# A change to a kernel

A Trainium2 kernel in raw Bass. Each change is traced through the code before it is run; then its result is given, and at the end why.

## The inputs

From the reference program:

~~~python
D_MODEL = 1024
BATCH = 1
SEQ = 256
DEPTH = 1
DEC_BATCH = 8
DEC_SEQ = 4
PAST_LEN = 2048
PAGE_SIZE = 128
GDN_HEADS = 4
GDN_DK = 128
GDN_DV = 128
GDN_CONV = 4
GDN_CHUNK = 64
GDN_QK = GDN_HEADS * GDN_DK
GDN_V = GDN_HEADS * GDN_DV
GDN_CONV_CH = 2 * GDN_QK + GDN_V
MOBA_HEADS = 8
MOBA_HD = 64
MOBA_BLOCK = 256
MOBA_TOPK = 3
Q_BLOCK = 32
MOBA_W = MOBA_HEADS * MOBA_HD
MIX_W = GDN_V + MOBA_W
IN_W = GDN_CONV_CH + 2 * GDN_HEADS + GDN_V + 3 * MOBA_W
D_FF = ((8 * D_MODEL // 3) + 127) // 128 * 128
N_MOD = 9
EPS = 1e-6
kernel_name = "hymba_gdn_moba_macaron_adaln_step"
_drawn_inputs = setup_inputs
def setup_inputs(seed: int = 0) -> dict:
    key = jax.random.key(seed)
    ks = jax.random.split(key, 24)
    f32 = jnp.float32
    def nrm(k, shape, s=1.0):
        return jax.random.normal(k, shape, f32) * s
    n_pages = PAST_LEN // PAGE_SIZE
    n_phys = (5 * DEC_BATCH * n_pages + 3) // 4
    perm = jax.random.permutation(ks[6], n_phys)
    page_table = perm[: DEC_BATCH * n_pages].reshape(DEC_BATCH, n_pages).astype(jnp.int32)
    dt = jnp.exp(jax.random.uniform(ks[16], (DEPTH, GDN_HEADS), f32, math.log(1e-3), math.log(1e-1)))
    return {
        "x_prompt": nrm(ks[0], (BATCH, SEQ, D_MODEL)),
        "x_sample": nrm(ks[1], (DEC_BATCH, DEC_SEQ, D_MODEL)),
        "c_prompt": nrm(ks[2], (BATCH, D_MODEL)),
        "c_sample": nrm(ks[3], (DEC_BATCH, D_MODEL)),
        "cache_k": nrm(ks[4], (DEPTH, n_phys, PAGE_SIZE, MOBA_HEADS, MOBA_HD)),
        "cache_v": nrm(ks[5], (DEPTH, n_phys, PAGE_SIZE, MOBA_HEADS, MOBA_HD)),
        "page_table": page_table,
        "state_gdn": nrm(ks[7], (DEPTH, DEC_BATCH, GDN_HEADS, GDN_DK, GDN_DV), 0.5),
        "state_conv": nrm(ks[8], (DEPTH, DEC_BATCH, GDN_CONV - 1, GDN_CONV_CH)),
        "w_ada": nrm(ks[9], (DEPTH, D_MODEL, N_MOD * D_MODEL), 0.5 * D_MODEL ** -0.5),
        "b_ada": nrm(ks[10], (DEPTH, N_MOD * D_MODEL), 0.1),
        "norm_w": 1.0 + nrm(ks[11], (DEPTH, 3, D_MODEL), 0.05),
        "ffn_up": nrm(ks[12], (DEPTH, 2, D_MODEL, 2 * D_FF), D_MODEL ** -0.5),
        "ffn_down": nrm(ks[13], (DEPTH, 2, D_FF, D_MODEL), D_FF ** -0.5),
        "w_in": nrm(ks[14], (DEPTH, D_MODEL, IN_W), D_MODEL ** -0.5),
        "conv_w": nrm(ks[17], (DEPTH, GDN_CONV, GDN_CONV_CH), GDN_CONV ** -0.5),
        "a_log": jnp.log(jax.random.uniform(ks[15], (DEPTH, GDN_HEADS), f32, 1.0, 16.0)),
        "dt_bias": dt + jnp.log(-jnp.expm1(-dt)),
        "gdn_norm_w": 1.0 + nrm(ks[18], (DEPTH, GDN_DV), 0.05),
        "w_out": nrm(ks[19], (DEPTH, MIX_W, D_MODEL), MIX_W ** -0.5),
        "final_norm_w": 1.0 + nrm(ks[20], (D_MODEL,), 0.05),
    }
def setup_inputs(seed=0):
    import zlib
    import numpy as np
    out = dict(_drawn_inputs(seed))
    spreads = {}
    factors = {'gdn_norm_w': 7.336}
    for name, (base, spread) in spreads.items():
        noise = np.random.default_rng([zlib.crc32(name.encode()), seed]).standard_normal(out[name].shape)
        drawn = base * np.exp(spread * noise) if base else spread * noise
        out[name] = jnp.asarray(drawn.astype(out[name].dtype))
    for name, factor in factors.items():
        out[name] = (out[name] * factor).astype(out[name].dtype)
    return out
~~~

## The kernel

This version passes the check below. Parts that the changes do not touch are left out, as marked.

~~~python
from contextlib import ExitStack
import numpy as np
# ... lines 3 to 8 stand in the diff
AX_X = mybir.AxisListType.X
P = 128
D = 1024
KD = D // P
SEQ = 256
NB = 8
NT = 4
NS = NB * NT
TOK = SEQ + NS
F = 2816
FC = F // P
NMOD = 9
NR = 1 + NB
HG = 4
# ... lines 23 to 33 left out
BLK = 256
# ... lines 35 to 38 left out
RING = 4
KVR = 8
KU = 12
PHASE = NB * NBLK
UP_TILES = FC // 2
ADA_FIRST = 4
ADA_TILES = NMOD * D // 512
def const_layout():
# ... lines 47 to 49 left out
    at, out = 0, {}
# ... lines 51 to 54 left out
def make_consts():
# ... lines 56 to 79 left out
    own = np.zeros((P, 2, 32))
# ... lines 81 to 91 left out
    put("bdm", ((i % NS) // NT)[:, None] == np.arange(NB)[None, :])
    return c
def build_program(nc, a, o):
    lay, cwidth = const_layout()
    with ExitStack() as ctx:
        def sb(name, shape, dt=F32):
            return ctx.enter_context(nc.sbuf_tensor(name, shape, dt))
# ... lines 99 to 104 stand in the diff
        def shaped(v, *shape):
            n = int(np.prod(shape))
            v = v[:, 0:n]
            if len(shape) == 2:
                v = v.rearrange("p (a b) -> p a b", a=shape[0])
            if len(shape) == 3:
                v = v.rearrange("p (a b c) -> p a b c", a=shape[0], b=shape[1])
            return v
        def carver(flat):
            at = [0]
            def take(*shape):
                n = int(np.prod(shape))
                assert at[0] + n <= flat.shape[1], (at, n)
                v = shaped(flat[:, at[0]:at[0] + n], *shape)
# ... lines 119 to 131 stand in the diff
        coef = sb("coef", [P, KD, NR])
        gate = sb("gate", [P, KD, NR])
        samp = sb("samp", [P, 2, NB, NT])
        pvec = sb("pvec", [P, 153])
        eps = sb("eps", [P, 1])
        cT = sb("cT", [P, KD, 32])
        adaf = sb("adasb", [P, 1024])
# ... lines 139 to 148 stand in the diff
        cin = pro(D)
        csil = pro(D)
        prow = pro(P)
        crow = pro(P)
        srow = pro(CC * P)
        reg = carver(region)
# ... lines 155 to 192 left out
        sq8 = shaped(wflat[:, SQ_AT:SQ_AT + 8 * TOK], 8, TOK)
        RS = shaped(wflat[:, RS_AT:RS_AT + 8 * TOK], 8, TOK)
        WQ = gd(HG * NB, 8)
        VN, WT, NTl = X, Pv, gR
        VX = shaped(QK.rearrange("p a b -> p (a b)"), NB, P)
        QD = shaped(DT.rearrange("p a b -> p (a b)"), NPROB, P)
        sqg = shaped(QK.rearrange("p a b -> p (a b)"), 8, TOK)
        dead = const[:, lay["biasS"][0]:lay["biasS"][1]]
# ... lines 201 to 208 stand in the diff
        GB = gsm(6, 8)
        G9 = gsm(NPROB)
        B9 = gsm(NPROB)
        cum = gsm(18)
        ecum = gsm(18)
        bek = gsm(NPROB)
        at_ = carver(region)
        S = at_(2, PAST)
        ktb = shaped(wflat[:, 8964:8964 + 2048], 2, 2, 512)
# ... lines 218 to 252 left out
        s_w = [sem(f"s_w{i}_landed") for i in range(RING)]
        s_adamm = sem("s_ada_psum")
        s_adaev = sem("s_ada_copied")
        s_adaT = sem("s_ada_transposed")
# ... lines 257 to 259 left out
        s_sq = sem("s_squares")
        s_ss = sem("s_sumsq_psum")
        s_ln = sem("s_ln")
        s_rstd = sem("s_rstd")
# ... lines 264 to 269 stand in the diff
        s_hid = sem("s_hidden")
        s_dpart = sem("s_down_tile_read")
        s_sub = sem("s_sublayer_psum")
        s_dve = sem("s_dve_chain")
# ... lines 274 to 296 left out
        s_out = sem("s_outputs")
# ... lines 298 to 355 left out
        LOOP = len(tiles)
        for i in range(5):
            tiles += [("up", 0, 1 + 2 * i), ("ada", 6 + 2 * i), ("up", 0, 2 + 2 * i), ("ada", 7 + 2 * i)]
        tiles += [("down", 0, 0, 0), ("ada", 16), ("down", 0, 0, 1), ("ada", 17), ("down", 0, 0, 2)]
        tiles += [("down", 0, 1, t) for t in range(3)]
        tiles += [("in", j) for j in range(7)]
        tiles += [("up", 1, j) for j in range(UP_TILES)]
        tiles += [("down", 1, g, t) for g in range(2) for t in range(3)]
        number = {t: n for n, t in enumerate(tiles)}
        def released(t):
            if t[0] == "ada":
                return s_adamm, t[1] + 1
            if t[0] == "up":
                return s_up, FC * t[1] + 2 * t[2] + 2
            if t[0] == "down":
                if t[3] < 2:
# ... lines 372 to 377 stand in the diff
                j = t[2] if j is None else j
                return [(w[:, :, 256 * g:256 * g + 256], wup[t[1]][:, :, g, bass.ds(j * 256, 256)]) for g in range(2)]
            if t[0] == "ada":
                j = t[1] if j is None else j
                return [(w[:, 4 * k:4 * k + 4, :], wada[:, 4 * k:4 * k + 4, bass.ds(j * 512, 512)]) for k in range(2)]
            if t[0] == "down":
                n = min(8, FC - 8 * t[3]) // 2
# ... lines 385 to 388 left out
        def k_unit(n, x):
            slot = n % 3
# ... lines 391 to 393 left out
        def v_page(q, x):
            at = 4 * v_quad(q) + x
# ... lines 396 to 415 left out
        def page(eng, table, dst, which, landed):
            p = eng.value_load(ptab[0:1, bass.ds(table, 1)], min_val=0, max_val=NPHYS - 1)
            eng.dma_start(dst, cache[which][bass.ds(p, 1), :, :].rearrange("a p n -> (a p) n")).then_inc(landed, 16)
# ... lines 419 to 439 left out
        def _(sp):
            sp.dma_start(const[:, 0:lay["tri"][0]], a["consts"][:, 0:lay["tri"][0]]).then_inc(s_cst, 16)
            def load(n):
                t = tiles[n]
                if n >= RING:
                    sp.wait_ge(*released(tiles[n - RING]))
                for dst, src in halves(t, n % RING):
                    sp.dma_start(dst, src).then_inc(s_w[n % RING], 16)
            load(0)
            sp.wait_ge(s_par, 16 * 6)
            for n in range(1, LOOP + 4):
                load(n)
            sp.dma_start(const[:, lay["tri"][0]:cwidth], a["consts"][:, lay["tri"][0]:cwidth]).then_inc(s_cst2, 16)
            with sp.Fori(1, 5) as i:
                for k in range(4):
                    kind, slot = ("up", "ada", "up", "ada")[k], (LOOP + k) % RING
                    if kind == "up":
                        j = i * 2 + 1 + k // 2
                        sp.wait_ge(s_up, j * 2 - 2)
                        t = ("up", 0, 0)
                    else:
                        j = i * 2 + 6 + k // 2
                        sp.wait_ge(s_adamm, j - 1)
                        t = ("ada", 0)
                    for dst, src in halves(t, slot, j):
                        sp.dma_start(dst, src).then_inc(s_w[slot], 16)
            first_in = number[("in", 0)]
# ... lines 467 to 475 stand in the diff
            stream_rest(sp, 0)
            for g in range(2):
                sp.wait_ge(s_PV, 30 + 2 * g)
                for k in range(2):
                    sp.dma_start(wo[g][:, 4 * k:4 * k + 4, :], wout[:, 4 * k:4 * k + 4, 512 * g:512 * g + 512]).then_inc(s_wo[g], 16)
            sp.wait_ge(s_gdn, 1)
            sp.wait_ge(s_okv, 16 * 7)
            for n in range(first_in + 7, len(tiles)):
                load(n)
        @block.gpsimd
        def _(pool):
            pool.dma_start(xin[:, 0:2, :], a["x_prompt"][0].rearrange("(t p) d -> p t d", p=P)).then_inc(s_x, 16)
            pool.dma_start(xin[0:NS, 2, :], a["x_sample"].rearrange("b t d -> (b t) d")).then_inc(s_x, 16)
# ... lines 489 to 491 left out
            def square(ni):
                for c in range(KD):
                    pool.wait_ge(s_h, KD * ni + c + 1)
                    nc.gpsimd.tensor_tensor(xs[:, c, :], h[:, c, :], h[:, c, :], ALU.mult).then_inc(s_sq, 1)
            square(0)
# ... lines 497 to 505 stand in the diff
            pool.wait_ge(s_kvd, 3)
            for name, buf in (("k", ktok), ("v", vtok)):
                pool.dma_start(o[name + "_prompt"][0, 0].rearrange("(t p) h d -> p t (h d)", p=P), buf[:, 0:2, :]).then_inc(s_okv, 16)
                pool.dma_start(o[name + "_sample"][0].rearrange("b t h d -> (b t) (h d)"), buf[0:NS, 2, :]).then_inc(s_okv, 16)
# ... lines 510 to 515 left out
            pool.wait_ge(*copied(("up", 7)))
            for hh in range(HG):
                pool.dma_start(o["gdn_sample"][0, :, hh].rearrange("b k v -> k b v"), st[hh]).then_inc(s_out, 16)
# ... lines 519 to 521 left out
            pool.dma_start(o["y_prompt"][0].rearrange("(t p) n -> p t n", p=P), ytok[:, 0:2, :]).then_inc(s_out, 16)
            pool.dma_start(o["y_sample"].rearrange("b t n -> (b t) n"), ytok[0:NS, 2, :]).then_inc(s_out, 16)
            pool.wait_ge(s_out, 16 * 6)
# ... lines 525 to 539 left out
        def _(pe):
            def T(out, in_, n):
                return nc.tensor.transpose(out, in_, ident[0:n, 0:n])
            def landed(n):
                pe.wait_ge(s_w[n % RING], 32 * (n // RING + 1))
# ... lines 545 to 549 left out
            def ada_mm(j, slot, wait, bank=None):
                pe.wait_ge(*wait)
                if not isinstance(j, int) or j >= 2:
                    pe.wait_ge(s_adaev, j - 1)
# ... lines 554 to 557 left out
                m.then_inc(s_adamm, 1)
# ... lines 559 to 561 left out
            def ada_T(j, odd, bank=None):
                pe.wait_ge(s_adaev, j + 1)
                if not isinstance(j, int) or j >= 2:
                    pe.wait_ge(s_modr, j - 1)
# ... lines 566 to 582 stand in the diff
                    pe.wait_ge(s_hs, ni + 1)
                pe.wait_ge(s_hn, KD * ni + k + 1)
            def sumsq(ni):
                for k in range(KD):
                    pe.wait_ge(s_sq, KD * ni + k + 1)
                    m = nc.tensor.matmul(ps[sum_bank(ni)][:, 0:TOK], ones, xs[:, k, :], start=(k == 0), stop=(k == KD - 1))
                m.then_inc(s_ss, 1)
            def down(l):
# ... lines 591 to 605 stand in the diff
                            m.then_inc(s_dpart, 1)
                        if l == 0 and g == 0 and t == 0:
                            ada_mm(16, *tile(("ada", 16)), bank=0)
                        elif l == 0 and g == 0 and t == 1:
                            ada_T(16, 0, bank=2)
                            ada_mm(17, *tile(("ada", 17)), bank=1)
                        elif l == 0 and g == 0:
                            ada_T(17, 1, bank=3)
                            pe.wait_ge(s_modr, ADA_TILES)
            def tile(t):
                n = number[t]
                return n % RING, (s_w[n % RING], 32 * (n // RING + 1))
            def features():
# ... lines 619 to 625 left out
                for c in range(KD):
                    if c >= 4:
                        pe.wait_ge(s_h, c - 3)
                    for t in range(3):
                        n = P if t < 2 else NS
# ... lines 631 to 633 left out
            for j in range(ADA_FIRST):
                ada_mm(j, *tile(("ada", j)))
                if j == 0:
                    features()
                if j:
# ... lines 639 to 652 stand in the diff
                    ada_mm(i * 2 + 6 + k, slot, (s_w[slot], i * 32 + 32 * ((LOOP + 1 + 2 * k) // RING + 1)))
            ada_T(15, 1)
            pe.wait_ge(s_modr, 15)
            down(0)
# ... lines 657 to 673 left out
            for i in range(6):
                src = sc8[0:8, 2 * (i // 3), :]
                spread = gE[0:8, i // 3, :]
# ... lines 677 to 706 left out
            def attention(s):
                if s < HM:
# ... lines 709 to 712 left out
                    mm(ps[5][:, P:3 * P], mqT[r:r + HD, c, P:SEQ], mkT[r:r + HD, c, 0:SEQ], start=True, stop=True).then_inc(s_sc, 1)
# ... lines 714 to 723 left out
                if 2 <= s < HM + 2:
# ... lines 725 to 733 left out
                    mm(out[:, P:SEQ], vtok[:, 1, x * HD:(x + 1) * HD], psT[:, x % 2, SEQ:3 * P], start=False, stop=True).then_inc(s_pav, 1)
# ... lines 735 to 762 left out
            def values(n):
# ... lines 764 to 781 left out
                for y in range(2):
                    q = 2 * n + y
                    for half in range(2):
                        pe.wait_ge(s_vq[half][v_quad(q)], 32 * (q // 4 + 1))
# ... lines 786 to 836 left out
            for j in range(5):
                b = bank(("gram", j))
                for x, p in enumerate(range(2 * j, min(2 * j + 2, NPROB))):
                    if p == 8:
                        k_, qk_ = smp[:, 1, :], smp[:, 0:2, :]
                    else:
                        cols = slice((p // 4) * P, (p // 4 + 1) * P)
# ... lines 844 to 852 left out
            def sample(l):
# ... lines 854 to 869 left out
                elif l in (4, 5):
                    pe.wait_ge(s_vx, 1)
                    for x in range(4 * l - 16, 4 * l - 12):
                        hh, half = x // 2, x % 2
# ... lines 874 to 940 left out
            for g in range(2):
                pe.wait_ge(s_wo[g], 32)
                for part in (range(4, 8), range(4)):
                    if part[0] == 0 and g == 0:
                        pe.wait_ge(s_gdn, 1)
                    for i in range(4):
                        for k in part:
                            m = mm(ps[4 * (1 - g) + i][:, 0:TOK], wo[g][:, k, i * P:(i + 1) * P], mix[:, k, :],
                                   start=(k == 4), stop=(k == 3))
                        if part[0] == 0:
# ... lines 951 to 961 stand in the diff
            for q in range(6):
                t, half = q // 2, q % 2
                n = P if t < 2 else NS
                for c in range(4):
                    m = T(ps[1 + q][0:n, c * P:(c + 1) * P], hn[:, 4 * half + c, t * P:t * P + n], P)
                m.then_inc(s_yT, 1)
        @block.scalar
        def _(act):
            def fn(out, in_, func, **kw):
                return nc.scalar.activation(out, in_, func, **kw)
            def own(ins, s=s_act, count=[0]):
                count[0] += 1
                ins.then_inc(s, 1)
                act.wait_ge(s, count[0])
# ... lines 976 to 984 left out
            fn(csil[0:NR, :], cin[0:NR, :], ACT.Silu).then_inc(s_cs, 1)
            def norm(ni):
                fn(pab[:, 3:4], eps[0:8, :], ACT.Ln)
                act.wait_ge(s_ss, ni + 1)
                fn(rstd[:, :], ps[sum_bank(ni)][:, 0:TOK], ACT.Ln, scale=1.0 / D, bias=eps[:, 0:1]).then_inc(s_ln, 1)
                act.wait_ge(s_ln, ni + 1)
                fn(rstd[:, :], rstd[:, :], ACT.Exp, scale=-0.5).then_inc(s_rstd, 1)
                if ni < 3:
# ... lines 993 to 1004 stand in the diff
                    act.wait_ge(s_hid, f + (FC * l - 1))
                fn(sgate[:, odd, :], ps[2 * odd][:, 0:TOK], ACT.Silu).then_inc(s_silu, 1)
            for j in range(ADA_FIRST):
                ada_copy(j, j % 2)
                if j == 0:
                    act.dma_start(wab[:, :, :], win[:, :, 1536:1544]).then_inc(s_wab, 16)
                    act.dma_start(ptab[:, :], a["ptab"]).then_inc(s_pt, 16)
                    act.wait_ge(s_ini, 3)
# ... lines 1013 to 1031 stand in the diff
                src, kind, c = ps[win_turn(q) % 8][:, 0:TOK], (q - 12) // 4, q % 4
                if kind == 0:
                    ins = fn(zs[:, c, :], src, ACT.Silu)
                elif kind == 1:
                    ins = nc.scalar.mul(mqT[:, c, :], src, HD ** -0.5)
                else:
                    ins = nc.scalar.copy((mkT, mvT)[kind - 2][:, c, :], src)
                ins.then_inc(s_zm, 1)
            def conv_silu(grp):
                for j in range(4):
# ... lines 1042 to 1044 left out
                    fn(Cv[:, cc, SEQ:TOK].rearrange("p (b t) -> p b t", b=NB),
                       Yb[:, j, 3 + SEQ:XW].rearrange("p (b s) -> p b s", b=NB)[:, :, 0:NT], ACT.Silu).then_inc(s_csil, 1)
# ... lines 1047 to 1050 left out
            nc.scalar.copy(abT[:, :], ps[AB_TURN % 8][0:8, 0:TOK]).then_inc(s_ab, 1)
# ... lines 1052 to 1061 left out
            fn(sc8[0:8, 1, :], sc8[0:8, 1, :], ACT.Ln, bias=1.0).then_inc(s_sp, 1)
            for q in range(20, 28):
                zqkv(q)
            for q in range(0, 6, 2):
                act.wait_ge(s_kvT, q + 1)
                n = P if q < 4 else NS
                nc.scalar.copy(ktok[0:n, q // 2, :], ps[q][0:n, :]).then_inc(s_kvt, 1)
            act.wait_ge(s_qz, 1)
            act.wait_ge(s_zm, 16)
            for c in range(4):
                for hh in range(2):
                    rows, head = slice(HD * hh, HD * hh + HD), 2 * c + hh
                    nc.scalar.copy(Qbd[rows, c, :, NT * head:NT * head + NT],
                                   mqT[rows, c, SEQ:TOK].rearrange("p (b t) -> p b t", b=NB)).then_inc(s_qbd, 1)
            act.sem_inc(s_ktA, 2)
            for m in range(4 * 2 * NBLK):
                act.wait_ge(s_kt, 2 * m + 1)
                act.wait_ge(s_qk, m + 1)
                nc.scalar.copy(ktb[:, m % 2, 0, :], ps[2 * (m % 2)][:, :]).then_inc(s_ktA, 1)
# ... lines 1081 to 1083 left out
                if 1 <= s <= HM:
# ... lines 1085 to 1088 left out
                    nc.scalar.copy(psT[:, x % 2, :], ps[6][:, 0:3 * P]).then_inc(s_pTe, 1)
# ... lines 1090 to 1115 left out
            fn(sq8, Cv[:, 0:8, :], ACT.Square).then_inc(s_qks, 1)
            act.wait_ge(*copied(("cum",)))
            fn(ecum, cum, ACT.Exp).then_inc(s_ecum, 1)
            for j in range(3):
                act.wait_ge(*copied(("row", j)))
                pr = probs(j)
                fn(EG[:, pr[0]:pr[-1] + 1, :], gR[:, pr[0]:pr[-1] + 1, :], ACT.Exp).then_inc(s_eg, 1)
            act.wait_ge(s_df, 1)
            fn(DT, DT, ACT.Exp).then_inc(s_dt, 1)
            probabilities(1)
            act.wait_ge(*copied(("l2", 7)))
            own(fn(RS, RS, ACT.Ln))
            fn(RS, RS, ACT.Exp, scale=-0.5).then_inc(s_rse, 1)
            for n in range(2, 2 * NBLK):
                probabilities(n)
            act.wait_ge(*copied(("o1",)))
            fn(sqg[:, 0:HG, :], goT, ACT.Square).then_inc(s_go, 1)
# ... lines 1133 to 1144 stand in the diff
                n = P if q < 4 else NS
                nc.scalar.copy(ytok[0:n, q // 2, 0:512], ps[1 + q][0:n, :]).then_inc(s_y, 1)
        @block.vector
        def _(dve):
            v = nc.vector
            def own(ins, count=[0]):
                count[0] += 1
                ins.then_inc(s_dve, 1)
                dve.wait_ge(s_dve, count[0])
# ... lines 1154 to 1157 left out
            v.tensor_copy(cT[:, :, 0:NR], ps[4][:, 0:P].rearrange("p (k r) -> p k r", k=KD)[:, :, 0:NR]).then_inc(s_cT, 1)
# ... lines 1159 to 1164 left out
            def mod_tile(j, odd, bank=None):
                dve.wait_ge(s_adaT, j + 1)
                part = ps[6 + odd if bank is None else bank][:, :].rearrange("p (c g r) -> p c r g", c=4, g=4)[:, :, 0:NR, :]
                at = bass.ds(j * 4, 4)
                v.tensor_reduce(modT[:, at, :], part, AX_X, ALU.add).then_inc(s_modr, 1)
                dve.wait_ge(s_modr, j + 1)
                v.tensor_tensor(modT[:, at, :], modT[:, at, :], bw[:, at].unsqueeze(2).to_broadcast([P, 4, NR]),
                                ALU.add).then_inc(s_mod, 1)
            def norm(ni):
                if ni < 3:
                    dve.wait_ge(s_mod, ADA_FIRST if ni == 0 else ADA_TILES)
                    sh = modT[:, 3 * ni * KD:(3 * ni + 1) * KD, :]
                    own(v.scalar_tensor_tensor(coef[:, :, :], modT[:, (3 * ni + 1) * KD:(3 * ni + 2) * KD, :], 1.0,
                                           nw[:, KD * ni:KD * ni + KD].unsqueeze(2).to_broadcast([P, KD, NR]), ALU.add, ALU.mult))
                dve.wait_ge(s_rstd, ni + 1)
                if ni == 3:
                    for c in range(KD):
                        v.scalar_tensor_tensor(hn[:, c, :], h[:, c, :], nw[:, 24 + c:25 + c], rstd[:, :], ALU.mult, ALU.mult).then_inc(s_hn, 1)
                    return
                def smp4(x):
# ... lines 1185 to 1210 stand in the diff
                    v.scalar_tensor_tensor(h[:, m, 0:SEQ], b[:, 0:SEQ], gt[:, m, 0:1], h[:, m, 0:SEQ], ALU.mult, ALU.add)
                    v.tensor_tensor(bt(h[:, m, SEQ:TOK]), bt(h[:, m, SEQ:TOK]), samp[:, m % 2], ALU.add).then_inc(s_h, 1)
# ... lines 1213 to 1231 stand in the diff
            for q in range(CC):
                dve.wait_ge(s_win, q + 1)
                v.tensor_copy(XC[:, q, 3:3 + SEQ], ps[q % 8][:, 0:SEQ])
                v.tensor_copy(XCs[:, q, :, 3:7], bt(ps[q % 8][:, SEQ:TOK])).then_inc(s_xc, 1)
            for grp in range(3):
                dve.wait_ge(s_xc, 4 * grp + 4)
                for tap in range(CONV):
                    for j in range(4):
# ... lines 1240 to 1245 left out
                        else:
                            dve.wait_ge(s_conv, op - 3)
                            ins = v.scalar_tensor_tensor(Yb[:, j, 0:YW], src, w, Yb[:, j, 0:YW], ALU.mult, ALU.add)
# ... lines 1249 to 1257 left out
            for i in range(2):
                ins = v.tensor_tensor(gE[0:8, i, :].rearrange("p (h n) -> p h n", h=HG),
# ... lines 1260 to 1291 left out
            def biased(s):
                if s < HM:
# ... lines 1294 to 1296 left out
                    v.scalar_tensor_tensor(psS[:, s % 2, :], cst("dist"), 2.0 ** -(s + 1), ps[5][:, 0:3 * P],
                                           ALU.mult, ALU.add).then_inc(s_paS, 1)
# ... lines 1299 to 1301 left out
                if 2 < s < HM + 2 and s % 2:
                    c = (s - 2) // 2
                    dve.wait_ge(s_pav, 2 * c + 2)
                    v.tensor_copy(mix[:, 4 + c, 0:SEQ], ps[7][:, 0:SEQ]).then_inc(s_pao, 1)
            def block_logits(n):
# ... lines 1307 to 1309 left out
                at, one = slice(blk * BLK, (blk + 1) * BLK), slice(blk, blk + 1)
                v.tensor_reduce(gts[:, g, one], b, AX_X, ALU.add)
                v.tensor_tensor(S[:, g, at], b, cst("biasS")[:, at], ALU.add).then_inc(s_lev, 1)
                dve.wait_ge(s_lev, n + 2)
                v.tensor_reduce(bmx[:, g, one], S[:, g, at], AX_X, ALU.max).then_inc(s_bmx, 1)
            def selection(g):
# ... lines 1316 to 1331 left out
                v.tensor_scalar(pen[:, g, 0:NBLK], pen[:, g, 0:NBLK], negm[:, g:g + 1], None, ALU.add).then_inc(s_pen, 1)
            dve.wait_ge(s_csil, CC)
            dve.wait_ge(s_own, 1)
            v.tensor_tensor(sown.rearrange("p g n -> p (g n)"), ps[6][:, 384:448], cst("biasO"), ALU.add).then_inc(s_owns, 1)
            for m in range(4 * 2 * NBLK):
# ... lines 1337 to 1348 left out
                elif n == 2 * NBLK - 1:
                    v.tensor_copy(Pv, G9.unsqueeze(2).to_broadcast([P, NPROB, P])).then_inc(s_gbc, 1)
# ... lines 1351 to 1396 left out
            for c in range(8):
                v.tensor_scalar(RS[:, c, :], filled(("l2", c))[:, 0:TOK], EPS, None, ALU.add).then_inc(s_ge, 1)
# ... lines 1399 to 1436 left out
            def sample(l):
                if l == 1:
                    v.tensor_copy(WQ[:, :, 0:4], filled(("W", 2))[:, 0:P].rearrange("p (x t) -> p x t", t=NT)).then_inc(s_ge, 1)
                elif l == 2:
# ... lines 1441 to 1445 left out
                    v.tensor_tensor(vx0, vx0, b[:, :, 0:4], ALU.subtract).then_inc(s_ge, 1)
                elif l == 3:
                    v.tensor_copy(VN[:, 8, :], filled(("vs",))[:, 0:P]).then_inc(s_ge, 1)
                    heads = "p (h n) -> p h n"
                    v.tensor_tensor(goT[:, :, SEQ:TOK], VX[:, 1, :].rearrange(heads, h=HG), filled(("os",))[:, 0:P].rearrange(heads, h=HG),
                                    ALU.add).then_inc(s_ge, 1)
                    dve.wait_ge(*copied(("os",)))
                    v.tensor_tensor(VX[:, 0:NB, :], VN[:, 8, :].unsqueeze(1).to_broadcast([P, NB, P]),
                                    cst("bdm").unsqueeze(2).to_broadcast([P, NB, P]), ALU.mult).then_inc(s_vx, 1)
                elif l in (4, 5):
                    for k in range(4 * l - 16, 4 * l - 12):
                        b = filled(("up", k))
                        for x in range(4):
                            hh, s = k // 2, 4 * (k % 2) + x
                            last = NT * (NB * hh + s) + NT - 1
                            ins = v.scalar_tensor_tensor(st[hh][:, s, :], st[hh][:, s, :], EG[:, 8, last:last + 1], b[:, x * P:(x + 1) * P],
                                                         ALU.mult, ALU.add)
                        ins.then_inc(s_ge, 1)
            for l in range(7):
                groups = range(3 if l < 2 else 2)
                for g in groups:
                    v.tensor_tensor(sel(Pv, g), grp3(filled(("P", l, g)), g),
                                    sel(B9, g).unsqueeze(2).to_broadcast([P, len(probs(g)), P]), ALU.mult).then_inc(s_ge, 1)
# ... lines 1469 to 1471 left out
                for g in groups:
                    if l == 0:
# ... lines 1474 to 1476 left out
                        v.tensor_tensor(sel(XT, g), idb, grp3(filled(("PX", 0, g)), g), ALU.subtract).then_inc(s_ge, 1)
                        continue
                    if l < 6:
                        v.tensor_tensor(sel(X, g), sel(X, g), grp3(filled(("XP", l, g)), g), ALU.subtract).then_inc(s_ge, 1)
                    v.tensor_tensor(sel(XT, g), sel(XT, g), grp3(filled(("PX", l, g)), g), ALU.subtract).then_inc(s_ge, 1)
# ... lines 1482 to 1489 left out
            v.tensor_copy(goT[:, :, P:SEQ], grp3(filled(("o1",)), 0)).then_inc(s_ge, 1)
            b = filled(("S2",))
            for x in range(HG):
                ins = v.scalar_tensor_tensor(S1[:, x, :], S1[:, x, :], EG[:, 4 + x, P - 1:P], b[:, x * P:(x + 1) * P],
                                             ALU.mult, ALU.add)
            ins.then_inc(s_ge, 1)
            into_mix(1)
            for hh in range(HG):
                v.tensor_scalar(sqg[:, HG + hh, :], filled(("rms", hh))[:, 0:TOK], 1.0 / P, EPS, ALU.mult, ALU.add).then_inc(s_ge, 1)
# ... lines 1499 to 1512 stand in the diff
                n = P if q < 4 else NS
                v.tensor_copy(ytok[0:n, q // 2, 512:D], ps[1 + q][0:n, :]).then_inc(s_y, 1)
OUT_SHAPES = [("y_prompt", (1, SEQ, D)), ("y_sample", (NB, NT, D)), ("k_prompt", (1, 1, SEQ, HM, HD)), ("v_prompt", (1, 1, SEQ, HM, HD)),
              ("gdn_prompt", (1, 1, HG, P, P)), ("conv_prompt", (1, 1, 3, CC * P)), ("k_sample", (1, NB, NT, HM, HD)),
              ("v_sample", (1, NB, NT, HM, HD)), ("gdn_sample", (1, NB, HG, P, P)), ("conv_sample", (1, NB, 3, CC * P))]
# ... lines 1518 to 1530 left out
~~~

## The check

Each version is built for the chip and then run in the instruction-level simulator with its race detector on. The run must end, and the outputs must be finite and agree with the reference within bounds. A version can fail by a data race, a semaphore race, a deadlock, NaN or inf, wrong values, a read of memory that it has not written, or a refusal by the build. The simulator fills memory that was never written with NaN and refuses most reads of bytes that still belong to an earlier tile.

## Change 1, to the kernel above

~~~diff
--- before.py
+++ after.py
@@ -3,6 +3,7 @@
 import concourse.bass as bass
 from concourse import mybir
 F32 = mybir.dt.float32
+F32R = mybir.dt.float32r
 I32 = mybir.dt.int32
 ALU = mybir.AluOpType
 ACT = mybir.ActivationFunctionType
@@ -99,6 +100,16 @@
         def sem(name):
             return ctx.enter_context(nc.semaphore(name))
         ps = [ctx.enter_context(nc.psum_tensor(f"bank{i}", [P, 512], F32)) for i in range(8)]
+        sizes = [("wring", RING * 4096), ("kv", KVR * 1024), ("hn", KD * TOK), ("xs", KD * TOK), ("region", 12864)]
+        plain, rounded = [], []
+        for made, dt, suffix in ((plain, F32, ""), (rounded, F32R, "_rounded")):
+            with ExitStack() as overlay:
+                for name, n in sizes:
+                    made.append(overlay.enter_context(nc.sbuf_tensor(name + suffix, [P, n], dt)))
+        for name, n in sizes:
+            sb(name + "_space", [P, n])
+        wflat, kvf, hnf, xsf, region = plain
+        wflatR, kvfR, hnfR, xsfR, regionR = rounded
         const = sb("const", [P, cwidth])
         def cst(name):
             return const[:, lay[name][0]:lay[name][1]]
@@ -119,13 +130,11 @@
                 at[0] += n
                 return v
             return take
-        wflat = sb("wring", [P, RING * 4096])
         wring = wflat[:, :].rearrange("p (s k n) -> p s k n", s=RING, k=8)
-        kv = sb("kv", [P, KVR, 2, 512])
+        kv = shaped(kvf, KVR, 2, 512)
         h = sb("h", [P, KD, TOK])
-        hn = sb("hn", [P, KD, TOK])
+        hn = shaped(hnf, KD, TOK)
         mix = hn
-        xsf = sb("xs", [P, KD * TOK])
         xs = shaped(xsf, KD, TOK)
         rstd = sb("rstd", [P, TOK])
         modT = sb("modT", [P, NMOD * KD, NR])
@@ -139,10 +148,15 @@
         adasb = shaped(adaf, 2, 512)
         sgf = sb("sgate", [P, 2 * TOK])
         sgate = shaped(sgf, 2, TOK)
-        region = sb("region", [P, 11952])
         ytok = shaped(region, 3, D)
-        hid = shaped(region, FC, TOK)
-        vown = sb("vown", [NS, 512])
+        hidf = shaped(region, 2 * FC, TOK)
+        hidR = shaped(regionR, 2 * FC, TOK)
+        hnR, xsR = shaped(hnfR, KD, TOK), shaped(xsfR, KD, TOK)
+        wringR = wflatR[:, :].rearrange("p (s k n) -> p s k n", s=RING, k=8)
+        whi = shaped(kvf, 2, 8, 512)
+        whiR = shaped(kvfR, 2, 8, 512)
+        tail = region[:, 11952:12864]
+        vown = tail[0:NS, 0:512]
         ptab = sb("ptab", [1, 2 * PHASE], I32)
         pro = carver(region)
         xin = pro(3, D)
@@ -201,8 +215,7 @@
         mq_at = CC * XW + 4 * XW + CC * TOK
         st = [shaped(region[:, mq_at + NB * P * x:mq_at + NB * P * (x + 1)], NB, P) for x in range(3)]
         st.append(shaped(dead[:, NB * P:2 * NB * P], NB, P))
-        gb = sb("gb", [P, 400])
-        gsm = carver(gb)
+        gsm = carver(tail[:, 512:912])
         abT = sb("abT", [8, TOK])
         wab = sb("wab", [P, KD, 8])
         pab = sb("pab", [8, 4])
@@ -264,6 +277,11 @@
         s_xs = sem("s_xs_chunks")
         s_hs = sem("s_hn_sample_ready")
         s_hn = sem("s_hn_chunks")
+        s_xl = sem("s_hn_rests")
+        s_whi = sem("s_tile_rounded")
+        s_wlo = sem("s_tile_rest")
+        s_hm = sem("s_hidden_product")
+        s_hh = sem("s_hidden_rounded")
         s_gate = sem("s_gate_psum")
         s_up = sem("s_up_psum")
         s_silu = sem("s_silu")
@@ -372,6 +390,14 @@
                     return s_dpart, 4 * t[1] + 2 * t[2] + t[3] + 1
                 return s_sub, 16 * t[1] + 4 * t[2] + 4
             return s_win, 4 * t[1] + 4 + (t[1] >= 4)
+        split = []
+        for l in range(2):
+            split += [("up", l, j) for j in range(UP_TILES)] + [("down", l, g, t) for g in range(2) for t in range(3)]
+        S1ST = UP_TILES + 6
+        def quarter(t, q):
+            if t[0] == "down" and t[3] == 2:
+                return [slice(0, 2), slice(2, 4), slice(4, 5), slice(5, 6)][q]
+            return slice(2 * q, 2 * q + 2)
         def halves(t, slot, j=None):
             w = wring[:, slot]
             if t[0] == "up":
@@ -467,9 +493,12 @@
             for n in range(LOOP + 20, first_in):
                 load(n)
             sp.wait_ge(s_pt, 16)
+            for n in range(first_in, first_in + 4):
+                load(n)
+            sp.wait_ge(s_sub, KD)
             for n in range(2):
                 k_step(sp, 0, n, 8 * n)
-            for n in range(first_in, first_in + 7):
+            for n in range(first_in + 4, first_in + 7):
                 load(n)
             sp.wait_ge(*released(("in", 4)))
             k_step(sp, 0, 2, 16)
@@ -497,9 +526,10 @@
             pool.wait_ge(s_adaT, ADA_TILES)
             pool.memset(adaf[:], 0.0).then_inc(s_qz, 1)
             pool.wait_ge(s_pt, 16)
+            square(1)
+            pool.wait_ge(s_sub, KD)
             for n in range(2):
                 k_step(pool, 1, n, 8 * n)
-            square(1)
             pool.wait_ge(*released(("in", 4)))
             k_step(pool, 1, 2, 16)
             pool.wait_ge(s_kvt, 3)
@@ -566,17 +596,24 @@
                 for i in range(4):
                     m = T(ps[6 + odd if bank is None else bank][:, i * P:(i + 1) * P], adasb[:, odd, i * P:(i + 1) * P], P)
                 m.then_inc(s_adaT, 1)
-            def up_tile(l, j, slot, wait, first=False):
-                pe.wait_ge(*wait)
+            def split_products(out, hi, lo, rhs_hi, rhs_lo, start, stop):
+                nc.tensor.matmul(out, hi, rhs_hi, start=start, stop=False)
+                nc.tensor.matmul(out, hi, rhs_lo, start=False, stop=False)
+                return nc.tensor.matmul(out, lo, rhs_hi, start=False, stop=stop)
+            def up_tile(l, j, slot, side, first=False):
                 for s in range(2):
                     if not first:
                         pe.wait_ge(s_hid, j * 2 + (FC * l + s - 1))
                     for half, done in ((0, s_gate), (1, s_up)):
                         for k in range(KD):
+                            if s == 0 and half == 0 and k % 2 == 0:
+                                pe.wait_ge(s_wlo, j * 4 + (4 * S1ST * l + k // 2 + 1))
                             if first and s == 0 and half == 0:
                                 normed(2 * l, k)
-                            m = nc.tensor.matmul(ps[2 * s + half][:, 0:TOK], wring[:, slot, k, 256 * half + P * s:256 * half + P * s + P],
-                                                 hn[:, k, :], start=(k == 0), stop=(k == KD - 1))
+                                pe.wait_ge(s_xl, KD * l + k + 1)
+                            cols = slice(256 * half + P * s, 256 * half + P * s + P)
+                            m = split_products(ps[2 * s + half][:, 0:TOK], whiR[:, side, k, cols], wringR[:, slot, k, cols],
+                                               hnR[:, k, :], xsR[:, k, :], k == 0, k == KD - 1)
                         m.then_inc(done, 1)
             def normed(ni, k):
                 if k == 0:
@@ -591,15 +628,18 @@
                 pe.wait_ge(s_hid, FC * (l + 1))
                 for g in range(2):
                     for t in range(3):
-                        landed(number[("down", l, g, t)])
+                        u = split.index(("down", l, g, t))
                         slot = number[("down", l, g, t)] % RING
+                        pe.wait_ge(s_wlo, 4 * u + 4)
                         n = min(8, FC - 8 * t)
                         for i in range(4):
                             if l == 0 and g == 0 and t == 0 and i == 3:
                                 pe.wait_ge(s_modr, 16)
                             for f in range(n):
-                                m = nc.tensor.matmul(ps[4 * (1 - g) + i][:, 0:TOK], wring[:, slot, f, i * P:(i + 1) * P],
-                                                     hid[:, 8 * t + f, :], start=(t == 0 and f == 0), stop=(t == 2 and f == n - 1))
+                                cols = slice(i * P, (i + 1) * P)
+                                m = split_products(ps[4 * (1 - g) + i][:, 0:TOK], whiR[:, u % 2, f, cols], wringR[:, slot, f, cols],
+                                                   hidR[:, 8 * t + f, :], hidR[:, FC + 8 * t + f, :],
+                                                   t == 0 and f == 0, t == 2 and f == n - 1)
                             if t == 2:
                                 m.then_inc(s_sub, 1)
                         if t < 2:
@@ -639,14 +679,14 @@
                     ada_T(j - 1, (j - 1) % 2)
             sumsq(0)
             ada_T(3, 1)
-            up_tile(0, 0, *tile(("up", 0, 0)), first=True)
+            up_tile(0, 0, number[("up", 0, 0)] % RING, 0, first=True)
             ada_mm(4, *tile(("ada", 4)))
             ada_mm(5, *tile(("ada", 5)))
             ada_T(4, 0)
             with pe.Fori(0, 5) as i:
                 for k in range(2):
                     slot = (LOOP + 2 * k) % RING
-                    up_tile(0, i * 2 + 1 + k, slot, (s_w[slot], i * 32 + 32 * ((LOOP + 2 * k) // RING + 1)))
+                    up_tile(0, i * 2 + 1 + k, slot, (1 + k) % 2)
                     ada_T(i * 2 + 5 + k, (5 + k) % 2)
                     slot = (LOOP + 1 + 2 * k) % RING
                     par[0] = 6 + k
@@ -951,11 +991,11 @@
                             m.then_inc(s_sub, 1)
             sumsq(2)
             for j in range(3):
-                up_tile(1, j, *tile(("up", 1, j)), first=(j == 0))
+                up_tile(1, j, number[("up", 1, j)] % RING, (S1ST + j) % 2, first=(j == 0))
             with pe.Fori(0, 2) as i:
                 for k in range(4):
                     n = number[("up", 1, 3)] + k
-                    up_tile(1, i * 4 + 3 + k, n % RING, (s_w[n % RING], i * 32 + 32 * (n // RING + 1)))
+                    up_tile(1, i * 4 + 3 + k, n % RING, (S1ST + 3 + k) % 2)
             down(1)
             sumsq(3)
             pe.wait_ge(s_hn, KD * 3 + KD)
@@ -993,12 +1033,26 @@
                     sh = modT[:, 3 * ni * KD:(3 * ni + 1) * KD, :]
                     for c in range(KD):
                         act.wait_ge(s_xs, KD * ni + c + 1)
-                        fn(hn[:, c, 0:SEQ], xs[:, c, 0:SEQ], ACT.Identity, bias=sh[:, c, 0:1]).then_inc(s_hn, 1)
+                        fn((hn if ni == 1 else hnR)[:, c, 0:SEQ], xs[:, c, 0:SEQ], ACT.Identity, bias=sh[:, c, 0:1]).then_inc(s_hn, 1)
             def ada_copy(j, odd):
                 act.wait_ge(s_adamm, j + 1)
                 if not isinstance(j, int) or j >= 2:
                     act.wait_ge(s_adaT, j - 1)
                 nc.scalar.copy(adasb[:, odd, :], ps[4 + odd][:, :]).then_inc(s_adaev, 1)
+            def round_quarters(u, qs, i=0, step=0):
+                t, n = split[u], number[split[u]]
+                if 0 in qs:
+                    act.wait_ge(s_w[n % RING], i * (8 * step * (1 + (u < S1ST))) + 32 * (n // RING + 1))
+                    if u == S1ST:
+                        act.wait_ge(s_sub, 12)
+                    elif u == S1ST + 1:
+                        act.wait_ge(s_sub, 16)
+                    elif u >= 2:
+                        free, count = released(split[u - 2])
+                        act.wait_ge(free, i * (2 * step) + count)
+                for q in qs:
+                    c = quarter(t, q)
+                    nc.scalar.copy(whiR[:, u % 2, c, :], wring[:, n % RING, c, :]).then_inc(s_whi, 1)
             def gate_silu(l, f, odd):
                 act.wait_ge(s_gate, f + (FC * l + 1))
                 if l or not isinstance(f, int) or f >= 2:
@@ -1013,19 +1067,26 @@
                     act.dma_start(pab[0:HG, 0:1], a["dt_bias"].rearrange("o h -> h o")).then_inc(s_pab, 16)
                     act.dma_start(pab[0:HG, 1:2], a["a_log"].rearrange("o h -> h o")).then_inc(s_pab, 16)
             norm(0)
+            round_quarters(0, range(4))
             gate_silu(0, 0, 0)
             gate_silu(0, 1, 1)
             ada_copy(4, 0)
             ada_copy(5, 1)
+            round_quarters(1, range(4))
             with act.Fori(0, 5) as i:
                 for k in range(2):
                     gate_silu(0, i * 4 + (2 + 2 * k), 0)
+                    round_quarters(2 + k, (0, 1), i, 2)
                     gate_silu(0, i * 4 + (3 + 2 * k), 1)
+                    round_quarters(2 + k, (2, 3), i, 2)
                     ada_copy(i * 2 + (6 + k), k)
-            for j in (16, 17):
-                act.wait_ge(s_adamm, j + 1)
-                act.wait_ge(s_adaT, j - 1)
-                nc.scalar.copy(adasb[:, j % 2, :], ps[j % 2][:, :]).then_inc(s_adaev, 1)
+            for u in range(UP_TILES + 1, S1ST):
+                round_quarters(u, range(4))
+                if u < UP_TILES + 3:
+                    j = 16 + u - UP_TILES - 1
+                    act.wait_ge(s_adamm, j + 1)
+                    act.wait_ge(s_adaT, j - 1)
+                    nc.scalar.copy(adasb[:, j % 2, :], ps[j % 2][:, :]).then_inc(s_adaev, 1)
             norm(1)
             def zqkv(q):
                 act.wait_ge(s_win, win_turn(q) + 1)
@@ -1133,12 +1194,21 @@
             act.wait_ge(*copied(("rms", HG - 1)))
             own(fn(sqg[:, HG:8, :], sqg[:, HG:8, :], ACT.Ln))
             fn(sqg[:, HG:8, :], sqg[:, HG:8, :], ACT.Exp, scale=-0.5).then_inc(s_gr, 1)
+            round_quarters(S1ST, range(4))
             norm(2)
-            for f in range(6):
-                gate_silu(1, f, f % 2)
+            for j in range(3):
+                gate_silu(1, 2 * j, 0)
+                round_quarters(S1ST + j + 1, (0, 1))
+                gate_silu(1, 2 * j + 1, 1)
+                round_quarters(S1ST + j + 1, (2, 3))
             with act.Fori(0, 2) as i:
-                for k in range(8):
-                    gate_silu(1, i * 8 + (6 + k), k % 2)
+                for k in range(4):
+                    gate_silu(1, i * 8 + (6 + 2 * k), 0)
+                    round_quarters(S1ST + 4 + k, (0, 1), i, 4)
+                    gate_silu(1, i * 8 + (7 + 2 * k), 1)
+                    round_quarters(S1ST + 4 + k, (2, 3), i, 4)
+            for u in range(S1ST + UP_TILES + 1, 2 * S1ST):
+                round_quarters(u, range(4))
             norm(3)
             for q in range(0, 6, 2):
                 act.wait_ge(s_yT, q + 1)
@@ -1185,26 +1255,51 @@
                     return x[:, :, SEQ:TOK].rearrange("p c (b t) -> p c b t", b=NB)
                 def spread(x):
                     return x[:, :, 1:NR].unsqueeze(3).to_broadcast([P, KD, NB, NT])
+                parts = ni != 1
+                def rest(c):
+                    dve.wait_ge(s_hn, KD * ni + c + 1)
+                    v.scalar_tensor_tensor(xsR[:, c, 0:SEQ], xs[:, c, 0:SEQ], sh[:, c, 0:1], hn[:, c, 0:SEQ], ALU.add, ALU.subtract).then_inc(s_xl, 1)
                 for c in range(KD):
                     v.scalar_tensor_tensor(xs[:, c, 0:SEQ], h[:, c, 0:SEQ], coef[:, c, 0:1], rstd[:, 0:SEQ], ALU.mult, ALU.mult).then_inc(s_xs, 1)
-                    if c:
-                        continue
-                    own(v.tensor_tensor(xs[:, :, SEQ:TOK], h[:, :, SEQ:TOK], rstd[:, SEQ:TOK].unsqueeze(1).to_broadcast([P, KD, NS]), ALU.mult))
-                    own(v.tensor_tensor(smp4(hn), smp4(xs), spread(coef), ALU.mult))
-                    v.tensor_tensor(smp4(hn), smp4(hn), spread(sh), ALU.add).then_inc(s_hs, 1)
+                    if c == 0:
+                        own(v.tensor_tensor(xs[:, :, SEQ:TOK], h[:, :, SEQ:TOK], rstd[:, SEQ:TOK].unsqueeze(1).to_broadcast([P, KD, NS]), ALU.mult))
+                        own(v.tensor_tensor(smp4(xs), smp4(xs), spread(coef), ALU.mult))
+                        if not parts:
+                            v.tensor_tensor(smp4(hn), smp4(xs), spread(sh), ALU.add).then_inc(s_hs, 1)
+                            continue
+                        own(v.tensor_tensor(smp4(xs), smp4(xs), spread(sh), ALU.add))
+                        own(v.tensor_copy(hnR[:, :, SEQ:TOK], xs[:, :, SEQ:TOK]))
+                        v.tensor_tensor(xsR[:, :, SEQ:TOK], xs[:, :, SEQ:TOK], hn[:, :, SEQ:TOK], ALU.subtract).then_inc(s_hs, 1)
+                    elif parts:
+                        rest(c - 1)
+                if parts:
+                    rest(KD - 1)
             def hidden(l, f, odd):
                 dve.wait_ge(s_silu, f + (FC * l + 1))
                 dve.wait_ge(s_up, f + (FC * l + 1))
-                at = bass.ds(f, 1)
-                v.tensor_tensor(hid[:, at, :].rearrange("p o n -> p (o n)"), sgate[:, odd, :], ps[2 * odd + 1][:, 0:TOK],
-                                ALU.mult).then_inc(s_hid, 1)
-            def residual(si):
+                both = sgate[:, odd, :]
+                v.tensor_tensor(both, both, ps[2 * odd + 1][:, 0:TOK], ALU.mult).then_inc(s_hm, 1)
+                dve.wait_ge(s_hm, f + (FC * l + 1))
+                def chunk(x, f):
+                    return x[:, bass.ds(f, 1), :].rearrange("p o n -> p (o n)")
+                v.tensor_copy(chunk(hidR, f), both).then_inc(s_hh, 1)
+                dve.wait_ge(s_hh, f + (FC * l + 1))
+                v.tensor_tensor(chunk(hidR, f + FC), both, chunk(hidf, f), ALU.subtract).then_inc(s_hid, 1)
+            def rest_quarters(u, qs, i=0, step=0):
+                t, slot = split[u], number[split[u]] % RING
+                for q in qs:
+                    c = quarter(t, q)
+                    dve.wait_ge(s_whi, i * (4 * step) + (4 * u + q + 1))
+                    v.tensor_tensor(wringR[:, slot, c, :], wring[:, slot, c, :], whi[:, u % 2, c, :], ALU.subtract).then_inc(s_wlo, 1)
+            def residual(si, between):
                 mod = modT[:, (3 * si + 2) * KD:(3 * si + 3) * KD, :]
                 gt = mod
                 if si != 1:
                     own(v.tensor_scalar(gate[:, :, :], mod, 0.5, None, ALU.mult))
                     gt = gate
                 for m in range(KD):
+                    if m == 4:
+                        rest_quarters(between, range(4))
                     dve.wait_ge(s_sub, KD * si + m + 1)
                     b = ps[4 + m] if m < 4 else ps[m - 4]
                     own(v.tensor_tensor(samp[:, m % 2], bt(b[:, SEQ:TOK]), gt[:, m, 1:NR].unsqueeze(2).to_broadcast([P, NB, NT]), ALU.mult))
@@ -1213,19 +1308,27 @@
             for j in range(ADA_FIRST):
                 mod_tile(j, j % 2)
             norm(0)
+            rest_quarters(0, range(4))
             hidden(0, 0, 0)
             hidden(0, 1, 1)
             mod_tile(4, 0)
+            rest_quarters(1, range(4))
             with dve.Fori(0, 5) as i:
                 for k in range(2):
                     hidden(0, i * 4 + (2 + 2 * k), 0)
+                    rest_quarters(2 + k, (0, 1), i, 2)
                     hidden(0, i * 4 + (3 + 2 * k), 1)
+                    rest_quarters(2 + k, (2, 3), i, 2)
                     mod_tile(i * 2 + (5 + k), 1 - k)
             mod_tile(15, 1)
+            rest_quarters(UP_TILES + 1, range(4))
+            rest_quarters(UP_TILES + 2, range(4))
             mod_tile(16, 0, bank=2)
+            rest_quarters(UP_TILES + 3, range(4))
             mod_tile(17, 1, bank=3)
+            rest_quarters(UP_TILES + 4, range(4))
             dve.wait_ge(s_mod, ADA_TILES)
-            residual(0)
+            residual(0, UP_TILES + 5)
             norm(1)
             v.memset(XC[:, :, 0:3], 0.0)
             v.tensor_copy(XCs[:, :, :, 0:3], cst3[:, :, :].rearrange("p c (b i) -> p c b i", b=NB))
@@ -1499,14 +1602,22 @@
             dve.wait_ge(s_gr, 1)
             own(v.scalar_tensor_tensor(goT, goT, gnw, sqg[:, HG:8, :], ALU.mult, ALU.mult))
             v.tensor_tensor(mix[:, 0:HG, :], goT, zs, ALU.mult).then_inc(s_gdn, 1)
-            residual(1)
+            residual(1, S1ST)
             norm(2)
-            for f in range(6):
-                hidden(1, f, f % 2)
+            for j in range(3):
+                hidden(1, 2 * j, 0)
+                rest_quarters(S1ST + j + 1, (0, 1))
+                hidden(1, 2 * j + 1, 1)
+                rest_quarters(S1ST + j + 1, (2, 3))
             with dve.Fori(0, 2) as i:
-                for k in range(8):
-                    hidden(1, i * 8 + (6 + k), k % 2)
-            residual(2)
+                for k in range(4):
+                    hidden(1, i * 8 + (6 + 2 * k), 0)
+                    rest_quarters(S1ST + 4 + k, (0, 1), i, 4)
+                    hidden(1, i * 8 + (7 + 2 * k), 1)
+                    rest_quarters(S1ST + 4 + k, (2, 3), i, 4)
+            for u in range(S1ST + UP_TILES + 1, 2 * S1ST - 1):
+                rest_quarters(u, range(4))
+            residual(2, 2 * S1ST - 1)
             norm(3)
             for q in range(1, 6, 2):
                 dve.wait_ge(s_yT, q + 1)
~~~

### Trace

1. Hunks in order.
- `F32R` is added. Five buffers (`wring`, `kv`, `hn`, `xs`, `region`) are made under two names, F32 and F32R, then reserved as `_space`. `region` grows from 11952 to 12864 floats.
- `hidf`/`hidR` take 2·FC chunks of `region`. `whi` takes `kvf`. `vown` and the `gsm` carver move into `tail`; `sb("vown")` and `sb("gb")` go.
- New semaphores: `s_xl`, `s_whi`, `s_wlo`, `s_hm`, `s_hh`. New `split`, `S1ST`, `quarter`.
- SP and Pool: the first K/V steps wait for `s_sub` 8; `square(1)` moves ahead of them.
- PE: three products per matmul; `up_tile` and `down` wait on `s_wlo`.
- ACT: `round_quarters`, and `norm` writes `hnR`. DVE: `rest`, a three-step `hidden`, `rest_quarters`, and `residual` gains `between`.

2. Space. `region` gains 912 floats; the removed buffers were 512 and 400. Growth is zero. The overlays each allocate the same sizes from the same starting point and release them, then `_space` takes those bytes. `hidf` needs 44·288 = 12672, under 12864. `whi` needs 2·8·512 = 8192, the size of `kv`.

3. Are the split operands written before they are read? ACT writes `whiR`, DVE subtracts into `wringR` after `s_whi`, and PE waits on `s_wlo`. For `up_tile(0, 0)`, k = 0 waits for 1 and k = 6 waits for 4; tile u = 0 gives exactly 4 increments. For l = 1, j = 0 the base is 4·17 = 68, and u = 17 follows 17 tiles of 4. The low ring write is ordered after the DMA because ACT waited on `s_w` before its copy. `normed` and `s_xl` cover the hidden input halves; the sample columns are written by `tensor_copy(hnR...)` and the `xsR` subtraction before `s_hs`. This closes.

4. Do loop counts run true? In the layer 0 loop, `round_quarters(2 + k, ..., i, 2)` waits on `s_w` with i·(8·2·2) = 32i, one ring turn per trip. For u = 2 the base is tile 0, `s_up` 2, and each up tile yields two `s_up`, so two tiles per trip should add 4. The printed term is `i * (2 * step)` = 4i. For i = 4, u = 10: tile 8 needs 18, and 4·4 + 2 = 18. Correct. In `rest_quarters`, 4·2·i = 8i, two tiles of four. Layer 1 has step 4: 8i on `s_up`, 32i on `s_w`, 16i on `s_whi`. All agree.

5. Can the K/V move or the rounding tiles deadlock? `k_step` now waits for `s_sub` 8, reached by `down(0)`, whose tiles were loaded before it. `square(1)` waits on `s_h`, which follows `s_sub`. In `residual(1, S1ST)`, DVE at m = 4 waits for ACT, which waits for `s_sub` 12, produced by the first four output banks; PE needs no DVE step to go on. No cycle is visible. The place of `wo` is in left-out lines, so the 12/16 split cannot be tested further.

6. Does squaring overwrite `xsR` while PE reads it? `square(1)` waits for `s_h` 9 minus one residual chunk at a time; the first is 8·1 + 1, given after `s_sub` 1. The up matmuls precede `down(0)` on PE, and matmuls complete in order as the Trainium skill's TensorE page states. This closes.

7. Who else lives in the new part of `region`? Old `hid` spanned floats 0 to 6336. The new low halves are `chunk(hidR, f + FC)`, floats 6336 + 288f up to 12672. The layout gives `mq_at = CC * XW + 4 * XW + CC * TOK`. With XW = 3 + 256 + 8·7 = 315, that is 3780 + 1260 + 3456 = 8496; adding three buffers of 4·288 gives 11952, the old size exactly, which confirms XW. Then `st[0]` is 8496 to 9520, `st[1]` to 10544, `st[2]` to 11568. In layer 1, f = 7 writes 8352 to 8640 (into `st[0]`), f = 14 writes 10368 to 10656, f = 17 writes 11232 to 11520. So `st[0..2]` are overwritten by `hidden(1, 7..18)`.

8. Are all users of `st` finished then? DVE's own updates precede on its queue, with `s_ge`. The remaining reader is the DMA: `pool.wait_ge(*copied(("up", 7)))` and then `pool.dma_start(o["gdn_sample"]..., st[hh]).then_inc(s_out, 16)`. Before the change no later writer reached those bytes: old `hid` stopped at 6336 and `ytok` uses 0 to 3072. So the only visible wait on the four transfers is `pool.wait_ge(s_out, 16 * 6)`, after the `y` outputs.

9. Might an indirect chain order them? `hidden(1, 7)` waits for `s_silu`, `s_up`, `s_hm`, `s_hh`. Those go back through `norm(2)`, `s_ss` and `s_sq` to Pool squares; Pool's queue could put the squares after the DMA issue. Issue is not completion: the Trainium skill's DMA page says that only the full completion count shows the data movement done. `s_out` is not waited on in any changed ACT, DVE or PE line. The lines between the state store and the `y` store are left out, but they held no need for such a wait in the old layout, and the diff adds none. The old output waits elsewhere, such as `sp.wait_ge(s_okv, 16 * 7)`, concern other buffers.

10. Other `tail` tenants: `vown` and `gsm` hold attention and delta-rule data. DVE reads of `bek`, `G9` and `B9` precede `residual(1)` on DVE. Attention reads of `vown` end before `mix`, whose products precede `s_sub` 16. In layer 0 the prologue's `srow` ends at 3072 + 2048 + 256 + 1536 = 6912; its transposes precede the first up tile on PE. These close.

11. Weighing. The split arithmetic, counts and operand types trace clean. The widened hidden buffer lands on state that the Pool queue is still storing, and nothing printed orders the DMA's read of `st[0..2]` against the DVE write. A happens-before detector would meet this whatever the timing. Left-out Pool lines could hold a wait, which keeps some doubt. The forecast is a data race in layer 1, first at the low half of chunk 7.

Verdict before the run: it fails with a data race (chance of passing: 21 in 100).

### Result

The version read memory that it had not written, or went out of bounds.

~~~text
RuntimeError: Attempt to read data for sbuf tensor hn (id: 8) accessed memory that's potentially conflicting with
  - hn_rounded (line 108, 
~~~

## Trying a fix

The message, cut after "line 108,", says that a read through `hn` met bytes that `hn_rounded` holds. `norm(0)` on DVE writes the sample columns by `v.tensor_copy(hnR[...], ...)`, then subtracts `hn[:, :, SEQ:TOK]`: the same bytes under the other name. The new overlays and these mixed reads set it off. Plain reads of plainly written `xs` precede it and passed, so the last writer's name decides. A repair must read rounded values through the rounded name. The same slip stands in `rest`, in `hidden` with `hidf` and in `rest_quarters` with `whi`. Separately, steps 7 to 9 found DVE overwriting `st[0..2]` under the four `gdn_sample` output DMAs, three of which read those bytes. DVE, the writer, needs their 64 increments of `s_out` before `hidden(1, 7)`.

~~~diff
--- before.py
+++ after.py
@@ -1259,5 +1259,5 @@
                 def rest(c):
                     dve.wait_ge(s_hn, KD * ni + c + 1)
-                    v.scalar_tensor_tensor(xsR[:, c, 0:SEQ], xs[:, c, 0:SEQ], sh[:, c, 0:1], hn[:, c, 0:SEQ], ALU.add, ALU.subtract).then_inc(s_xl, 1)
+                    v.scalar_tensor_tensor(xsR[:, c, 0:SEQ], xs[:, c, 0:SEQ], sh[:, c, 0:1], hnR[:, c, 0:SEQ], ALU.add, ALU.subtract).then_inc(s_xl, 1)
                 for c in range(KD):
                     v.scalar_tensor_tensor(xs[:, c, 0:SEQ], h[:, c, 0:SEQ], coef[:, c, 0:1], rstd[:, 0:SEQ], ALU.mult, ALU.mult).then_inc(s_xs, 1)
@@ -1270,5 +1270,5 @@
                         own(v.tensor_tensor(smp4(xs), smp4(xs), spread(sh), ALU.add))
                         own(v.tensor_copy(hnR[:, :, SEQ:TOK], xs[:, :, SEQ:TOK]))
-                        v.tensor_tensor(xsR[:, :, SEQ:TOK], xs[:, :, SEQ:TOK], hn[:, :, SEQ:TOK], ALU.subtract).then_inc(s_hs, 1)
+                        v.tensor_tensor(xsR[:, :, SEQ:TOK], xs[:, :, SEQ:TOK], hnR[:, :, SEQ:TOK], ALU.subtract).then_inc(s_hs, 1)
                     elif parts:
                         rest(c - 1)
@@ -1285,5 +1285,5 @@
                 v.tensor_copy(chunk(hidR, f), both).then_inc(s_hh, 1)
                 dve.wait_ge(s_hh, f + (FC * l + 1))
-                v.tensor_tensor(chunk(hidR, f + FC), both, chunk(hidf, f), ALU.subtract).then_inc(s_hid, 1)
+                v.tensor_tensor(chunk(hidR, f + FC), both, chunk(hidR, f), ALU.subtract).then_inc(s_hid, 1)
             def rest_quarters(u, qs, i=0, step=0):
                 t, slot = split[u], number[split[u]] % RING
@@ -1291,5 +1291,5 @@
                     c = quarter(t, q)
                     dve.wait_ge(s_whi, i * (4 * step) + (4 * u + q + 1))
-                    v.tensor_tensor(wringR[:, slot, c, :], wring[:, slot, c, :], whi[:, u % 2, c, :], ALU.subtract).then_inc(s_wlo, 1)
+                    v.tensor_tensor(wringR[:, slot, c, :], wring[:, slot, c, :], whiR[:, u % 2, c, :], ALU.subtract).then_inc(s_wlo, 1)
             def residual(si, between):
                 mod = modT[:, (3 * si + 2) * KD:(3 * si + 3) * KD, :]
@@ -1605,4 +1605,5 @@
             residual(1, S1ST)
             norm(2)
+            dve.wait_ge(s_out, 16 * 4)
             for j in range(3):
                 hidden(1, 2 * j, 0)
~~~

Each rounded part is now written and read under one name, and no space or old count changes. The new wait takes 4 of the 6 `s_out` increments of 16 that the final Pool wait expects; the two `y` transfers come after DVE's writes to `ytok`, hence after the wait. Risks: VectorE operands mixing F32 and F32R may be refused, a left-out Pool line could hold the state store back, and left-out users of `region` or `kv` may hide another race. Passing is somewhat more likely than not. Chance of passing: 60 in 100.

The patched version passed the check.

The run confirms the five edits together; the patched version was not run on a chip. The four renames move no address and no order: against the reported refusal they only quiet the check, and no part of the change is lost. No run tested the wait alone. It stands earlier than needed: `hidden(1, 0)` to `hidden(1, 6)` end at 8352, below `st[0]`, so before the layer 1 `Fori` would do. That `y` transfers follow `ytok` writes, and that no other transfer raises `s_out`, rests on left-out lines; the final wait for 16 * 6 fits the six printed transfers.

## Why change 1 failed

Two tensor names on one address are two tensors to the simulator, and it refuses most reads through the name that did not write the bytes last. The rule comes from the message and the check's text. Before the change `hn` was one tensor. The writes were already ordered by `own`, `s_hn`, `s_hh` or `s_whi`, and both names carry 4-byte elements at one place. From the code, only the checker objects to this read.

The trace in hindsight. Step 3 went wrong. It named the `tensor_copy(hnR...)` and "the `xsR` subtraction" and closed, without noticing that the subtraction reads `hn`. It tested who writes the bytes and which semaphore orders them, and assumed that the name of the reader did not matter. The diff printed both names side by side, and the check states that most reads of bytes belonging to another tile are refused.

Step 11 repeated the error when it said that the operand types trace clean. It then ranked a layer 1 race first, although `norm(0)` comes far earlier on DVE.

Steps 7 to 9 named a second fault, and the printed numbers hold: chunk 7 covers 8352 to 8640 and `st[0]` starts at 8496. The first run stopped before layer 1, and no run had the renames without the wait, so no run shows this race. That no left-out Pool line orders the transfers stays likely. The patched version has the order in any case, through `dve.wait_ge(s_out, 16 * 4)`.

To carry over. Where a change lays two tensor names over the same bytes to get a second dtype, pair each read with its last write by name as well as by semaphore, because this simulator refused a read through the name that did not write last.
